# A change to a kernel

A Trainium2 kernel in raw Bass. Each change is traced through the code before it is run; then its result is given, and at the end why.

## The inputs

From the reference program:

~~~python
D_MODEL = 2048
BATCH = 1
SEQ = 256
DEPTH = 1
MLA_HEADS = 8
QK_NOPE = 128
QK_ROPE = 64
V_HEAD = 128
Q_LORA = 512
KV_LORA = 512
ROPE_THETA = 10000.0
SWA_Q_HEADS = 16
SWA_KV_HEADS = 2
SWA_GROUP = SWA_Q_HEADS // SWA_KV_HEADS
SWA_HEAD_DIM = 64
WINDOW = 128
BLOCK = 128
REL_BUCKETS = 32
REL_MAX_DIST = 128
MLP_HIDDEN = 4 * D_MODEL
EPS = 1e-6
MLA_WIDTH = MLA_HEADS * V_HEAD
SWA_WIDTH = SWA_Q_HEADS * SWA_HEAD_DIM
MIX_WIDTH = MLA_WIDTH + SWA_WIDTH
SWA_KV_WIDTH = SWA_KV_HEADS * SWA_HEAD_DIM
IN_WIDTH = Q_LORA + KV_LORA + QK_ROPE + SWA_WIDTH + 2 * SWA_KV_WIDTH
IN_SPLIT_POINTS = (
    Q_LORA,
    Q_LORA + KV_LORA,
    Q_LORA + KV_LORA + QK_ROPE,
    Q_LORA + KV_LORA + QK_ROPE + SWA_WIDTH,
    Q_LORA + KV_LORA + QK_ROPE + SWA_WIDTH + SWA_KV_WIDTH,
)
N_MEM = 256
D_MIX = D_MODEL
D_DELTA = D_MIX // 2
D_CONV = D_MIX - D_DELTA
DN_HEADS = 8
DN_HEAD_DIM = D_DELTA // DN_HEADS
DN_CONV_W = 4
DN_CHUNK = 64
CF_CONV_W = 31
XA_HEADS = 4
def setup_inputs(seed=0):
    out = dict(first_inputs(seed))
    for name, value in second_inputs(seed + 1).items():
        if name != "x":
            out[name + "_2"] = value
    return out
def setup_inputs(seed=0):
    import zlib
    import numpy as np
    out = dict(_drawn_inputs(seed))
    spreads = {}
    factors = {'q_a_norm': 6.762,
     'kv_a_norm': 4.733,
     'sinks': 5.742,
     'norm_mix_g_2': 3.559,
     'dn_norm_g_2': 8.0,
     'cf_dw_b_2': 3.141,
     'cf_ln_g_2': 19.651,
     'cf_ln_b_2': 19.602,
     'norm_xa_g_2': 8.0,
     'norm_mem_g_2': 8.0,
     'norm_mlp_g_2': 12.626,
     'norm_final_g_2': 8.004}
    for name, (base, spread) in spreads.items():
        noise = np.random.default_rng([zlib.crc32(name.encode()), seed]).standard_normal(out[name].shape)
        drawn = base * np.exp(spread * noise) if base else spread * noise
        out[name] = __import__('jax').numpy.asarray(drawn.astype(out[name].dtype))
    for name, factor in factors.items():
        out[name] = (out[name] * factor).astype(out[name].dtype)
    return out
~~~

## The kernel

This version passes the check below. Parts that the changes do not touch are left out, as marked.

~~~python
from contextlib import ExitStack
import numpy as np
import concourse.bass as bass
from concourse import mybir
P = 128
F32 = mybir.dt.float32
F32R = mybir.dt.float32r
BF16 = mybir.dt.bfloat16
I32 = mybir.dt.int32
ALU = mybir.AluOpType
ACT = mybir.ActivationFunctionType
AX = mybir.AxisListType.X
ADD, SUB, MUL, MAX, MIN = ALU.add, ALU.subtract, ALU.mult, ALU.max, ALU.min
NEG = -1.0e30
EPS = 1e-6
LOW = -87.0
D = 2048
KT = D // P
TWO_PI = 2.0 * np.pi
C1 = 6.28125
C2 = float(np.float32(np.round((TWO_PI - C1) * 2.0**22) / 2.0**22))
C3 = float(TWO_PI - C1 - C2)
MAGIC = 1.5 * 2.0**23
NW = 3
NR = 4
LEVELS = (1, 2, 4, 8, 16, 32, 64)
CONST_COLS = {}
# ... lines 28 to 48 left out
    at, cols = 0, []
# ... lines 50 to 55 left out
    def __init__(self, prog, name):
        self.prog, self.name, self.ops, self.seen = prog, name, [], {}
# ... lines 58 to 70 left out
def flat(ws):
    if ws is None:
        return
    if isinstance(ws, tuple) and len(ws) == 2 and isinstance(ws[0], str):
        yield ws
        return
    for w in ws:
        yield from flat(w)
class Prog:
    def __init__(self, nc):
        self.nc, self.count, self.owner = nc, {}, {}
        self.sync, self.pool, self.act, self.dve, self.pe = (
            Queue(self, n) for n in ("sync", "gpsimd", "scalar", "vector", "tensor"))
    def run(self, ctx):
        nc = self.nc
        sems = {n: ctx.enter_context(nc.semaphore(n)) for n in self.count}
        block = ctx.enter_context(nc.Block())
        def body(q):
            def emit(eng):
                for fn, sig, val in q.ops:
                    if fn is None:
                        eng.wait_ge(sems[sig], val)
                    elif sig is None:
                        fn(eng)
                    else:
                        fn(eng).then_inc(sems[sig], val)
            return emit
# ... lines 98 to 102 left out
class Stage:
    def __init__(self, p, name):
        self.p, self.name = p, name
    def act(self, out, in_, func, *w, **kw):
        return self.p.act.do(lambda e: e.activation(out, in_, func, **kw), w, self.name + "_a")
    def tt(self, out, a, b, op, *w):
        return self.p.dve.do(lambda e: e.tensor_tensor(out, a, b, op), w, self.name + "_v")
    def ptt(self, out, a, b, op, *w):
        return self.p.pool.do(lambda e: e.tensor_tensor(out, a, b, op), w, self.name + "_g")
    def ts(self, out, a, s1, op0, *w, s2=None, op1=None):
        if op1 is None:
            return self.p.dve.do(lambda e: e.tensor_scalar(out, a, s1, None, op0), w, self.name + "_v")
        return self.p.dve.do(lambda e: e.tensor_scalar(out, a, s1, s2, op0, op1), w, self.name + "_v")
    def stt(self, out, a, s, b, op0, op1, *w, accum_out=None):
        return self.p.dve.do(lambda e: e.scalar_tensor_tensor(out, a, s, b, op0, op1, accum_out=accum_out),
                             w, self.name + "_v")
    def red(self, out, a, op, *w):
        return self.p.dve.do(lambda e: e.tensor_reduce(out, a, AX, op), w, self.name + "_v")
    def copy(self, out, a, *w):
        return self.p.dve.do(lambda e: e.tensor_copy(out, a), w, self.name + "_v")
    def pred(self, out, mask, data, *w):
        return self.p.dve.do(lambda e: e.copy_predicated(out, mask, data), w, self.name + "_v")
    def recip(self, out, a, *w):
        return self.p.dve.do(lambda e: e.reciprocal(out, a), w, self.name + "_v")
    def vset(self, out, c, *w):
        return self.p.dve.do(lambda e: e.memset(out, c), w, self.name + "_v")
    def mm(self, out, l, r, *w, start=True, stop=True, sig=True):
        return self.p.pe.do(lambda e: e.matmul(out, l, r, start=start, stop=stop), w,
                            self.name + "_t" if sig else None)
    def tr(self, out, a, ident, *w, sig=True):
        return self.p.pe.do(lambda e: e.transpose(out, a, ident), w, self.name + "_t" if sig else None)
class Banks:
    def __init__(self, aps):
        self.aps, self.ready = aps, [(i, []) for i in range(len(aps))]
    def get(self):
        i, toks = self.ready.pop(0)
        return i, self.aps[i], toks
    def free(self, i, *toks):
        self.ready.append((i, list(toks)))
def rr(*gens):
    gens = list(gens)
    while gens:
        for g in list(gens):
            if next(g, "end") == "end":
                gens.remove(g)
        yield
def chain(*gens):
    for g in gens:
        yield from g
def one_step():
    yield
def build(nc, A, out):
    p = Prog(nc)
    base = -(-nc.sbuf_base // 64) * 64
    at = [base]
    def place(name, shape, dt, offset=None):
        n = int(np.prod(shape[1:])) * (2 if dt == BF16 else 4)
        if offset is None:
            offset = at[0]
            at[0] += -(-n // 64) * 64
        assert offset + n <= nc.sbuf_usable_end, (name, offset + n, nc.sbuf_usable_end)
        return nc.alloc_sbuf_tensor_at(name, shape, dt, offset=offset), offset
    Wt, _ = place("Wt", [P, NW, 2048], F32)
    WH, _ = place("WH", [P, NR, 1024], F32R)
    WL, _ = place("WL", [P, NR, 1024], F32R)
# ... lines 168 to 171 left out
    CST, _ = place("CST", [P, ncc], F32)
    COL1, _ = place("COL1", [P, 128], F32)
    COL2, _ = place("COL2", [P, 3], F32)
    DNW, _ = place("DNW", [P, 96], F32)
    CFW, _ = place("CFW", [P, 248], F32)
    IDB, _ = place("IDB", [P, P], BF16)
    RBB, _ = place("RBB", [P, 3, 64], BF16)
    SINK, _ = place("SINK", [P, 16], F32)
    ALOG, _ = place("ALOG", [P, 16], F32)
    CS, _ = place("CS", [P, 2, 2, 32], F32)
    SM, _ = place("SM", [P, 576], F32)
    JK, _ = place("JK", [P, 512], F32)
    ar0 = at[0]
    sm_at = [0]
    def small(n):
        a = SM[:, sm_at[0]:sm_at[0] + n]
        sm_at[0] += n
        assert sm_at[0] <= 576
        return a
    def arena(name, shape, off, dt=F32):
        return place(name, shape, dt, ar0 + off)[0]
    def inht(name, shape, off, dt=F32):
        return place(name, shape, dt, ht0 + off)[0]
    def inh(name, shape, off, dt=F32):
        return place(name, shape, dt, h0 + off)[0]
    def inxt(name, shape, off, dt=F32):
        return place(name, shape, dt, xt0 + off)[0]
    def cst(name):
        a, b = CONST_COLS[name]
        return CST[:, a:b]
    ps = [nc.alloc_psum_tensor(f"ps{i}", [P, 512], F32) for i in range(8)]
    G = [[ps[0], ps[1]], [ps[2], ps[3]]]
    banks = Banks([t[:, :] for t in ps[4:]])
    def dma(q, o, i, *w, sig):
        return q.do(lambda e: e.dma_start(o, i), w, sig, 16)
    plan, order = [], []
    def add_gemm(key, W, kts, chunks, segs=None):
        nk = kts[1] - kts[0]
        if segs is None:
            segs = [(ci, 0, nk) for ci in range(len(chunks))]
        seen, full = {}, []
        for ci, ka, kb in segs:
            first = ci not in seen
            seen[ci] = seen.get(ci, 0) + kb - ka
            full.append((ci, ka, kb, first, seen[ci] == nk))
            c0, w = chunks[ci]
            for k0 in range(kts[0] + ka, kts[0] + kb, 4):
                plan.append((W, k0, c0, w))
        order.append((key, chunks, full))
# ... lines 221 to 225 left out
    def pump():
        for g in list(bg):
            if next(g, "end") == "end":
                bg.remove(g)
    def finish_bg():
        while bg:
            pump()
# ... lines 233 to 235 left out
        W, k0, c0, w = plan[i]
# ... lines 237 to 258 left out
    st_g = Stage(p, "gemm")
    def gemm(key, X, xtok, evac):
        k, chunks, segs = order[state["gemm"]]
        assert k == key, (k, key)
        state["gemm"] += 1
        gset = {}
        for ci, ka, kb, first, last_seg in segs:
            c0, w = chunks[ci]
            if first:
                gset[ci] = state["gset"]
                state["gset"] ^= 1
            gs = gset[ci]
            tok = None
            for k2 in range(ka, kb, 2):
                i = state["half"]
                split_to(i + NR - 1)
                state["half"] += 1
                for kt in (k2, k2 + 1):
                    while xtok[kt] is None:
                        assert bg
                        pump()
                for kk in range(2):
                    kt = k2 + kk
                    wh, wl = (t[:, i % NR, kk * w:(kk + 1) * w] for t in (WH, WL))
                    start, stop = first and kt == ka, last_seg and kt == kb - 1
                    for tb in range(2):
                        o = G[gs][tb][:, 0:w]
                        xh, xl = X(0, kt)[:, tb * P:(tb + 1) * P], X(1, kt)[:, tb * P:(tb + 1) * P]
                        ready = (split_tok[i], xtok[kt], gfree[gs][tb] if start else None)
                        last = kk == 1 and tb == 1
                        st_g.mm(o, xh, wh, ready, start=start, stop=False, sig=False)
                        st_g.mm(o, xh, wl, start=False, stop=False, sig=False)
                        tok = st_g.mm(o, xl, wh, start=False, stop=stop, sig=last)
                pe_free[i] = tok
                pump()
            if last_seg:
                gfree[gs] = evac(ci, c0, w, [G[gs][tb][:, 0:w] for tb in range(2)], tok)
        return tok
    def cols(a, b):
        return [(c, min(512, b - c)) for c in range(a, b, 512)]
    up_chunks = [[(e * 1024, 512), (e * 1024 + 512, 512)] for e in range(8)]
    add_gemm("w_in", A["w_in"], (0, KT), [(1024, 512), (1536, 512), (2048, 320), (0, 512), (512, 512)])
    QKV = ["q0", "q1", "kv0", "kv1", "q2", "kv2", "kv3"]
    for key in QKV:
        c = 512 * int(key[-1])
        add_gemm(key, A["w_q_b" if key[0] == "q" else "w_kv_b"], (0, 4), [(c, 512)])
    add_gemm("w_out", A["w_out"], (0, KT), cols(0, D),
             [(0, 8, 16), (1, 8, 16), (0, 0, 8), (1, 0, 8), (2, 0, 16), (3, 0, 16)])
    def plan_mlp(tag, up, down):
        add_gemm(tag + "u0", up, (0, KT), up_chunks[0])
        for e in range(8):
            if e < 7:
                add_gemm(f"{tag}u{e + 1}", up, (0, KT), up_chunks[e + 1])
            add_gemm(f"{tag}d{e}", down, (8 * e, 8 * e + 8), cols(0, D))
    plan_mlp("m1", A["w_up"], A["w_down"])
# ... lines 314 to 318 left out
             [(0, 8, 16), (1, 8, 16), (0, 0, 8), (1, 0, 8), (2, 0, 16), (3, 0, 16)])
    add_gemm("xq", A["xa_wq_2"], (0, KT), cols(0, D))
    add_gemm("xo", A["xa_wo_2"], (0, KT), cols(0, D),
             [(0, 0, 12), (1, 0, 12), (0, 12, 16), (1, 12, 16), (2, 0, 16), (3, 0, 16)])
    plan_mlp("m2", A["mlp_w1_2"], A["mlp_w2_2"])
    c1 = CONST_COLS["le"][0]
    x_v = A["x"].rearrange("a (b p) n -> p (a b) n", p=P)
    q = p.sync
    GR = arena("GR", [112, P], 60416)
    GR2 = arena("GR2", [P, 3, P], 60928)
    PI = arena("PI", [P, 2 + 256], 62464, I32)
    RBF = arena("RBF", [P, 64], 63552)
    RB1 = arena("RB1", [P, 2, 64], 63808)
    PR = arena("PR", [2, P], 64320, I32)
    GR3 = arena("GR3", [3, P], 64832)
    GRA = arena("GRA", [16, P], 65344)
    PF = inht("PF", [P, 2 + 256], 29824)
    st0 = Stage(p, "prep")
    t_c = dma(q, CST[:, 0:c1], A["consts"][:, 0:c1], sig="ld_const")
    t_a = dma(q, GRA[:, :], A["attn_norm"].rearrange("(k p) -> k p", p=P), sig="ld_gain0")
    t_x = []
    def load_x(c):
        t_x.append(dma(q, H[:, :, c * 512:(c + 1) * 512], x_v[:, :, c * 512:(c + 1) * 512], sig=f"ld_x{c}"))
    load_x(0)
    load(0)
# ... lines 344 to 352 left out
    for name, n in rows:
        gcol[name] = 16 + r0
        r0 += n
    t_rows, t_misc, t_c2, t_late, t_rb = [], [], [], [], []
    t_z = st0.vset(RBF[:, :], 0.0)
    def gen_loads():
        dma(q, PR[0:2, :], A["positions"].rearrange("(b p) -> b p", p=P), sig="ld_misc")
# ... lines 360 to 377 left out
        yield
        dma(q, SINK[:, :], A["sinks"].partition_broadcast(P), sig="ld_late")
        dma(q, ALOG[:, 0:8], A["dn_a_log_2"].partition_broadcast(P), sig="ld_late")
        t_late.append(dma(q, ALOG[:, 8:16], A["dn_dt_bias_2"].partition_broadcast(P), sig="ld_late"))
        yield
        yield
    ident = cst("ident")
    def g1(name, kt):
        c = gcol[name] + kt
        return COL1[:, c:c + 1]
    bi, bk, bf = banks.get()
    t = st0.tr(bk[:, 0:16], GRA[:, :], ident[0:16, 0:16], bf, t_c, t_a)
    t_col0 = st0.copy(COL1[:, 0:16], bk[:, 0:16], t)
    banks.free(bi, t_col0)
    p.act.do(lambda e: e.preload_act_table_set("natural_log_exp_and_others"))
    t_cols, t_idb, t_rbb, t_pf = [], [], [], []
    def gen_prep():
        yield from gen_loads()
        bi, bk, bf = banks.get()
        st0.tr(bk[:, 0:112], GR[:, :], ident[0:112, 0:112], bf, t_rows, sig=False)
        st0.tr(bk[:, 112:208], GR2[0:96, 0, :], ident[0:96, 0:96], sig=False)
        st0.tr(bk[:, 208:332], GR2[0:124, 1, :], ident[0:124, 0:124], sig=False)
        t = st0.tr(bk[:, 332:456], GR2[0:124, 2, :], ident[0:124, 0:124])
        t_cols.extend([st0.copy(COL1[:, 16:128], bk[:, 0:112], t), st0.copy(DNW[:, :], bk[:, 112:208], t),
                       st0.copy(CFW[:, :], bk[:, 208:456], t)])
        banks.free(bi, t_cols)
        yield
        t_pr = st0.copy(GR3[0:2, :], PR[0:2, :], t_misc)
        t_pf.append(st0.copy(PF[:, 2:258], PI[:, 2:258], t_misc))
        t_idb.append(st0.copy(IDB[:, :], ident, t_c))
        a = st0.copy(RBB[:, 0, :], RBF[:, :], t_rb)
        b = st0.tt(RB1[:, 0, :], RBF[:, :], RBB[:, 0, :], SUB, a)
        yield
        bi, bk, bf = banks.get()
        t = st0.tr(bk[:, 0:3], GR3[0:3, :], ident[0:3, 0:3], t_pr, bf)
        a = st0.copy(RBB[:, 1, :], RB1[:, 0, :], b)
        b = st0.tt(RB1[:, 1, :], RB1[:, 0, :], RBB[:, 1, :], SUB, a)
        t_rbb.append(st0.copy(RBB[:, 2, :], RB1[:, 1, :], b))
        a = st0.copy(COL2[:, :], bk[:, 0:3], t)
        banks.free(bi, a)
        t_pf.append(st0.copy(PF[:, 0:2], COL2[:, 0:2], a))
        yield
    def gains(name):
        return t_col0 if name == "attn_norm" else t_cols
    def newton(st, r, x, t, scale, *w):
        a = st.ts(x, x, scale, MUL, w, s2=EPS, op1=ADD)
        b = st.stt(t, r, -0.5, r, MUL, MUL, w)
        b = st.tt(t, t, x, MUL, a, b)
        return st.stt(r, t, 1.5, r, ADD, MUL, b)
    jk = [None]
    def rsqrt_of(st, rs, ss, lv, scale, *w):
        a = st.act(lv, ss, ACT.Ln, w, t_c, scale=scale, bias=cst("eps"))
        a = st.act(rs, lv, ACT.Exp, a, scale=-0.5)
        return newton(st, rs, ss, lv, scale, a)
    def square_sum(st, src, dst, *w):
        jk[0] = st.act(JK[:, 0:src.shape[-1]], src, ACT.Square, w, jk[0], accum_out=dst)
        return jk[0]
    class Norm:
        def __init__(self, name, src, kts, gain, dst, done, row_gain=None, squared=False):
            self.st, self.src, self.kts, self.gain, self.dst, self.done = Stage(p, name), src, kts, gain, dst, done
            self.n, self.row_gain, self.squared = kts // 4, row_gain, squared
            self.sums = [small(2 * self.n).rearrange("p (b c) -> p b c", b=2) for _ in range(1 + (row_gain is not None))]
            self.ss, self.lv, self.rs, self.r1 = (small(2) for _ in range(4))
            self.sq, self.seen, self.tok = [], 0, None
        def chunk(self, c, toks, dfree=None):
# ... lines 443 to 476 left out
        def scale(self):
# ... lines 478 to 490 left out
            return a
        def ready(self):
            while self.tok is None:
                assert bg
                pump()
            return self.tok
    def h_chunk(tb, c):
        return H[:, tb, c * 512:(c + 1) * 512]
    def xt(part, kt):
        return XT[:, part, kt, :]
    def ht(part, kt):
        return HT[:, part, kt, :]
    def split2(st, hi, lo, src, *w):
        a = st.act(hi, src, ACT.Copy, *w)
        return st.tt(lo, src, hi.bitcast(F32), SUB, a, *w)
# ... lines 506 to 512 left out
    PC = arena("PC", [P, 2, 1024], 8192 - 8192)
    PS = arena("PS", [P, 2, 1344], 8192)
    BIAS = arena("BIAS", [P, 16, 2, P], 18944)
    CT = arena("CT", [P, 2, 8, 256], 35328, F32R)
    KD = arena("KD", [P, 2, 2, 2, 64], 51712)
    KRT = arena("KRT", [P, 256], 53760)
    RT = arena("RT", [P, 4, 256], 54784)
    TMP = arena("TMP", [P, 2, P], 58880)
    CC = inht("CC", [P, 64, 33], 16384, BF16)
    OH = inht("OH", [P, 64, 32], 20608, BF16)
    OHT = inht("OHT", [P, 2, 1024], 24704, BF16)
    ND = inht("ND", [P, 2, P], 28800)
    stb = Stage(p, "bias")
    t_bias = [None]
    def gen_angles():
        st = Stage(p, "rope0")
        ang, n, nh, nl, r, c = (RT[:, i // 2, (i % 2) * 128:(i % 2) * 128 + 64].rearrange("p (b k) -> p b k", b=2)
                                for i in range(6))
        for tb in range(2):
# ... lines 532 to 553 left out
    def gen_bias():
        st = stb
        a = st.ts(ND[:, 0, :], PF[:, 2:130], -1.0, MUL, t_pf, s2=PF[:, 0:1], op1=ADD)
        b = st.ts(ND[:, 1, :], PF[:, 2:130], -1.0, MUL, s2=PF[:, 1:2], op1=ADD)
        c = st.ts(TMP[:, 0, :], PF[:, 130:258], -1.0, MUL, s2=PF[:, 1:2], op1=ADD)
        b = st.pred(ND[:, 1, :], cst("ge").bitcast(I32), TMP[:, 0, :], b, c, t_c2)
        a = st.ts(ND[:, :, :], ND[:, :, :], 0.0, MAX, a, b)
        yield
        oht_free = None
        ends = [None, None]
        todo = [(blk, hf) for blk in range(2) for hf in range(2)]
        def above(k, *w):
            blk, hf = todo[k]
            nd = ND[:, blk, hf * 64:hf * 64 + 64].unsqueeze(2).to_broadcast([P, 64, 33])
            thr = cst("bounds").unsqueeze(1).to_broadcast([P, 64, 33])
            return st.tt(CC[:, :, :], nd, thr, ALU.is_ge, a, w)
        def onehot(c, free):
            return st.tt(OH[:, :, :], CC[:, :, 0:32], CC[:, :, 1:33], SUB, c, free)
        c = above(0)
        yield
        o = onehot(c, None)
        yield
        yield from gen_angles()
        for k, (blk, hf) in enumerate(todo):
            ev = []
            for g2 in range(2):
                bi, bk, bf = banks.get()
                bb = bk.bitcast(BF16)
                for g in range(8):
                    k0 = (g2 * 8 + g) * 4
                    t = st.tr(bb[:, g * P:(g + 1) * P], OH[:, k0:k0 + 4, :].rearrange("p k j -> p (k j)"),
                              IDB[:, :], o, bf, t_idb, sig=(g == 7))
                e = st.act(OHT[:, g2, :], bb, ACT.Copy, t, oht_free)
                ev.append(e)
                banks.free(bi, e)
            oh_free = t
            if k < 3:
                c = above(k + 1, o)
            yield
            for g2 in range(2):
                bi, bk, bf = banks.get()
                for g in range(8):
                    for part in range(3):
                        t = st.mm(bk[:, g * 64:(g + 1) * 64], OHT[:, g2, g * P:(g + 1) * P], RBB[:, part, :],
                                  ev[g2], bf, t_rbb, start=(part == 0), stop=(part == 2),
                                  sig=(g == 7 and part == 2))
                oht_free = t
                k0 = hf * 64 + g2 * 32
                dst = BIAS[:, :, blk, k0:k0 + 32].rearrange("p h k -> p k h")
                src = bk.rearrange("p (k h) -> p k h", h=16)
                if blk == 0:
                    e = st.tt(dst, src, cst("negq")[:, k0:k0 + 32].unsqueeze(2).to_broadcast([P, 32, 16]), ADD, t)
                else:
                    e = st.act(dst, src, ACT.Copy, t)
                banks.free(bi, e)
                ends[blk] = e
                if g2 == 0 and k < 3:
                    o = onehot(c, oh_free)
                yield
        t_bias[0] = ends
    tok_p = {}
    def ev_win(ci, c0, w, acc, tok):
        st = Stage(p, "evwin")
        res = []
        ci = (ci + 2) % 5
        for tb in range(2):
            dst = PC[:, tb, c0:c0 + w] if ci < 2 else PS[:, tb, c0 - 1024:c0 - 1024 + w]
            pre = n_in.ready()
            e = (st.act(dst, acc[tb], ACT.Copy, tok, pre, scale=n_in.rs[:, 0:1]) if tb == 0
                 else st.ts(dst, acc[tb], n_in.rs[:, 1:2], MUL, tok, pre))
# ... lines 624 to 628 left out
    tok_c = [[None] * 4, [None] * 4]
    n_c = [Norm(f"ln_c{ci}", lambda tb, c, o=512 * ci: PC[:, tb, o:o + 512], 4, nm,
                lambda part, kt, o=4 * ci: CT[:, part, o + kt, :], tok_c[ci])
           for ci, nm in enumerate(("q_a_norm", "kv_a_norm"))]
    Q = inht("Q", [P, 2, 1536], 0)
    KV = inht("KV", [P, 2, 2048], 12288)
    st2 = Stage(p, "rope")
    st3 = Stage(p, "swa")
    QST = inh("QST", [P, 8, 256], 0)
    KTD = inh("KTD", [P, 2, 256], 8192)
    PTS2 = [[inh(f"PTS0{i}", [P, 2, 3, P], 10240 + 3072 * i) for i in range(2)],
            [arena("PTS10", [P, 2, 3, P], 68096), inht("PTS11", [P, 2, 3, P], 28672)]]
    S = arena("S", [P, 2, 2, 4, P], 59904)
    t_win = [None]
    tok_q, tok_kv = {}, {}
    t_kr, t_swa = [None], [None]
    def rope(x1, x2, nh, *w):
        c, sn = (CS[:, i, :, :].unsqueeze(2).to_broadcast([P, 2, nh, 32]) for i in range(2))
        t = [RT[:, i, 0:64 * nh].rearrange("p (b h k) -> p b h k", b=2, h=nh) for i in range(4)]
        a = [st2.tt(t[0], x1, c, MUL, w, t_cs[0]), st2.tt(t[1], x2, sn, MUL),
             st2.tt(t[2], x2, c, MUL), st2.tt(t[3], x1, sn, MUL)]
        st2.tt(x1, t[0], t[1], SUB, a)
        return st2.tt(x2, t[2], t[3], ADD, a)
    def gen_swa():
        st = st3
        while (4, 1) not in tok_p or n_in.tok is None:
            yield
        hfree = [tok_x, n_in.sq]
        kr = PS[:, :, 0:64].unsqueeze(2)
        r = rope(kr[:, :, :, 0:32], kr[:, :, :, 32:64], 1, tok_p[(2, 0)], tok_p[(2, 1)])
        yield
        bi, bk, bf = banks.get()
        for tb in range(2):
            t = st.tr(bk[0:64, tb * P:(tb + 1) * P], PS[:, tb, 0:64], ident, r, bf)
        t_kr[0] = st.copy(KRT[0:64, :], bk[0:64, 0:256], t)
        banks.free(bi, t_kr[0])
        yield
        kc = []
        for tb in range(2):
            for g in range(2):
                src = PS[:, tb, 1088 + 64 * g:1152 + 64 * g].unsqueeze(1).to_broadcast([P, 2, 64])
                kc.append(st.copy(KD[:, tb, g, :, :], src, tok_p[(4, 0)], tok_p[(4, 1)]))
        bi, bk, bf = banks.get()
        for g in range(2):
            for tb in range(2):
                t = st.tr(bk[:, g * 256 + tb * P:g * 256 + (tb + 1) * P],
                          KD[:, tb, g, :, :].rearrange("p a d -> p (a d)"), ident, kc, bf)
        t_k = st.act(KTD[:, :, :].rearrange("p g t -> p (g t)"), bk, ACT.Copy, t, hfree)
        banks.free(bi, t_k)
        yield
        t_q = {}
        for pr in range(4):
            bi, bk, bf = banks.get()
            for i in range(2):
                for tb in range(2):
                    c = 64 + 128 * (2 * pr + i)
                    t = st.tr(bk[:, i * 256 + tb * P:i * 256 + (tb + 1) * P], PS[:, tb, c:c + 128], ident, bf,
                              [tok_p[(ci, tb)] for ci in (2, 3, 4)])
            t_q[pr] = st.act(QST[:, 2 * pr:2 * pr + 2, :].rearrange("p a t -> p (a t)"), bk, ACT.Copy, t, hfree)
            banks.free(bi, t_q[pr])
            if pr % 2:
                yield
        for _ in rr(swa_heads(0, t_q, t_k), swa_heads(1, t_q, t_k)):
            yield
        t_swa[0] = [tok_y[13], tok_y[15]]
    def swa_heads(par, t_q, t_k):
        st = Stage(p, f"swa{par}")
        mx, ms, es, sm_, rd = (small(8) for _ in range(5))
        s_free = pt_free = t_free = None
        PTS = PTS2[par]
        spare = [t_cols, t_rbb, t_pf, t_col0, t_bias[0], [n_in.sq, tok_x]]
        if par:
            for _ in range(4):
                yield
        sb = S[:, par, :, :, :]
        v = sb.rearrange("p b h k -> p (b h) k")
        for hg in (par, par + 2):
            g = hg // 2
            ready = []
            for i in range(4):
                h = 4 * hg + i
                pb, tile = (h % 2) * 64, h // 2
                bi, bk, bf = banks.get()
                q0 = QST[pb:pb + 64, tile, :]
                kk = KTD[pb:pb + 64, g, :]
                st.mm(bk[:, 0:128], q0[:, 0:128], kk[:, 0:128], t_q[tile // 2], t_k, bf, sig=False)
                t = st.mm(bk[:, 128:384], q0[:, 128:256], kk[:, 0:256])
                a = st.stt(sb[:, 0, i, :], bk[:, 0:128], 0.125, BIAS[:, h, 0, :], MUL, ADD, t, spare, s_free)
                b = st.stt(sb[:, 1, i, :], bk[:, 128:256], 0.125, BIAS[:, h, 1, :], MUL, ADD)
                c = st.stt(TMP[:, par, :], bk[:, 256:384], 0.125, BIAS[:, h, 1, :], MUL, ADD, t_free)
                t_free = d = st.pred(sb[:, 1, i, :], cst("ge").bitcast(I32), TMP[:, par, :], b, c)
                banks.free(bi, c)
                ready += [a, d]
                if i % 2:
                    yield
            sk = SINK[:, 4 * hg:4 * hg + 4].unsqueeze(1).to_broadcast([P, 2, 4])
            m3 = mx.rearrange("p (b h) -> p b h", b=2)
            a = st.red(mx, v, MAX, ready)
            a = st.tt(m3, m3, sk, MAX, a, t_late)
            c = st.tt(ms.rearrange("p (b h) -> p b h", b=2), sk, m3, SUB, a)
            b = st.ts(mx, mx, -1.0, MUL, a)
            yield
            e2 = st.act(es, ms, ACT.Exp, c)
            e1 = []
            for i in range(8):
                e1.append(st.act(v[:, i, :], v[:, i, :], ACT.Exp, b, bias=mx[:, i:i + 1], accum_out=sm_[:, i:i + 1]))
                if i % 4 == 3:
                    yield
            d = st.tt(sm_, sm_, es, ADD, e1, e2)
            d = st.recip(rd, sm_, d)
            n = st.tt(v, v, rd.unsqueeze(2).to_broadcast([P, 8, P]), MUL, d)
            yield
            yield
            ev = []
            for tb in range(2):
                bi, bk, bf = banks.get()
                for i in range(4):
                    t = st.tr(bk[:, i * P:(i + 1) * P], sb[:, tb, i, :], ident, n, bf, sig=(i == 3))
                for i in range(2):
                    bv = bk[:, 256 * i:256 * i + 256].rearrange("p (h q) -> p h q", h=2)
                    if tb == 0:
                        ev.append(st.act(PTS[i][:, :, 0, :], bv, ACT.Copy, t, pt_free, spare))
                    else:
                        for j, mk in ((1, "gt"), (2, "le")):
                            ev.append(st.tt(PTS[i][:, :, j, :], bv, cst(mk).unsqueeze(1).to_broadcast([P, 2, P]), MUL, t,
                                            pt_free, spare))
                banks.free(bi, ev)
            s_free = t
            yield
            while t_win[0] is None:
                yield
            bi, bk, bf = banks.get()
            for i in range(4):
                h = 4 * hg + i
                pb = (h % 2) * 64
                o = bk[pb:pb + 64, (i // 2) * 256:(i // 2) * 256 + 256]
                v0, v1 = (PS[:, tb, 1216 + 64 * g:1280 + 64 * g] for tb in range(2))
                st.mm(o, v0, PTS[i // 2][:, i % 2, 0:2, :].rearrange("p a q -> p (a q)"), ev, bf, stop=False, sig=False)
                t = st.mm(o[:, 128:256], v1, PTS[i // 2][:, i % 2, 2, :], start=False)
            pt_free = t
            kt = 8 + 2 * hg
            hi, lo = (XT[:, part, kt:kt + 2, :].rearrange("p a t -> p (a t)") for part in range(2))
            tok_y[kt] = tok_y[kt + 1] = split2(st, hi, lo, bk, t, t_win)
# ... lines 772 to 774 left out
    def gen_rope(c):
        yield
        h0 = (0, 2, 5)[c]
        nh = (2, 3, 3)[c]
        qv = Q[:, :, 192 * h0:192 * (h0 + nh)].rearrange("p b (h d) -> p b h d", h=nh)
        t_rope[c] = rope(qv[:, :, :, 128:160], qv[:, :, :, 160:192], nh, tok_q[c], t_kr[0])
        yield
    t_rope = [None] * 3
    def ev_tok(key):
        st = Stage(p, "ev" + key)
        c, isq = int(key[-1]), key[0] == "q"
        dst, norm = (Q, n_c[0]) if isq else (KV, n_c[1])
        def evac(ci, c0, w, acc, tok):
            res = []
            while not isq and t_bias[0] is None:
                pump()
            w_ = [tok, t_bias[0] if not isq else None, norm.ready()]
            for tb in range(2):
                d = dst[:, tb, c0:c0 + w]
                res.append(st.act(d, acc[tb], ACT.Copy, w_, scale=norm.rs[:, 0:1]) if tb == 0
                           else st.ts(d, acc[tb], norm.rs[:, 1:2], MUL, w_))
            (tok_q if isq else tok_kv)[c] = res
            if isq:
                bg.insert(0, gen_rope(c))
            return res
        return evac
# ... lines 801 to 804 left out
    SC = float((128 + 64) ** -0.5)
    a0 = CONST_COLS["zero"][0]
    begun = [False] * 8
    def gen_mla(h):
        st = Stage(p, f"mla{h % 6}")
        u = h % 6
        B = HB[u]
        mx, nm, sm_, rd = (small(2) for _ in range(4))
        hq = (0, 0, 1, 1, 1, 2, 2, 2)[h]
        while (t_swa[0] is None or h // 2 not in tok_kv or t_rope[hq] is None or (h and not begun[h - 1])
               or (h >= 6 and hb_free[u] is None)):
            yield
        last = [t_swa[0], n_c[0].tok, n_c[1].tok, tok_c, hb_free[u]]
        tq, tkv = [tok_q[(192 * h) // 512], tok_q[hq]], tok_kv[h // 2]
        bi, bk, bf = banks.get()
        for tb in range(2):
            st.tr(bk[:, tb * P:(tb + 1) * P], Q[:, tb, 192 * h:192 * h + 128], ident, bf, tq, sig=False)
        for tb in range(2):
            t = st.tr(bk[0:64, 256 + tb * P:256 + (tb + 1) * P], Q[:, tb, 192 * h + 128:192 * h + 192], ident,
                      t_rope[hq], sig=(tb == 1))
        e1 = st.act(B["QN"][:, :], bk[:, 0:256], ACT.Copy, t, last)
        e3 = st.act(B["QR"][0:64, :], bk[0:64, 256:512], ACT.Copy, t, last)
        banks.free(bi, e3)
        bi, bk, bf = banks.get()
        for tb in range(2):
            t = st.tr(bk[:, tb * P:(tb + 1) * P], KV[:, tb, 256 * h:256 * h + 128], ident, tkv, bf, sig=(tb == 1))
        e2 = st.copy(B["KN"][:, :], bk[:, 0:256], t, last)
        banks.free(bi, e2)
        yield
        begun[h] = True
        bi, bk, bf = banks.get()
        for o, qs, ks in ((bk[:, 0:128], 0, 128), (bk[:, 128:384], 128, 256)):
            st.mm(o, B["QN"][:, qs:qs + 128], B["KN"][:, 0:ks], e1, e2, bf, stop=False, sig=False)
            t = st.mm(o, B["QR"][0:64, qs:qs + 128], KRT[0:64, 0:ks], e3, t_kr[0], start=False)
        pp = B["PP"]
        a = st.stt(pp[:, 0:128], bk[:, 0:128], SC, cst("negq"), MUL, ADD, t, last)
        b = st.stt(pp[:, 128:384], bk[:, 128:384], SC, CST[:, a0:a0 + 256], MUL, ADD)
        banks.free(bi, b)
        a = st.red(mx[:, 0:1], pp[:, 0:128], MAX, a)
        b = st.red(mx[:, 1:2], pp[:, 128:384], MAX, b)
        c = st.ts(nm, mx, -1.0, MUL, a, b)
        yield
        a = st.act(pp[:, 0:128], pp[:, 0:128], ACT.Exp, c, bias=nm[:, 0:1], accum_out=sm_[:, 0:1])
        b = st.act(pp[:, 128:384], pp[:, 128:384], ACT.Exp, bias=nm[:, 1:2], accum_out=sm_[:, 1:2])
        yield
        c = st.recip(rd, sm_, a, b)
        a = st.ts(pp[:, 0:128], pp[:, 0:128], rd[:, 0:1], MUL, c)
        b = st.ts(pp[:, 128:384], pp[:, 128:384], rd[:, 1:2], MUL, c)
        yield
        bi, bk, bf = banks.get()
        for j in range(3):
            t = st.tr(bk[:, j * P:(j + 1) * P], pp[:, j * P:(j + 1) * P], ident, a, b, bf, sig=(j == 2))
        e = st.act(B["PT"][:, :], bk[:, 0:384], ACT.Copy, t, last)
        banks.free(bi, e)
        yield
        bi, bk, bf = banks.get()
        v0, v1 = (KV[:, tb, 256 * h + 128:256 * h + 256] for tb in range(2))
        st.mm(bk[:, 0:256], v0, B["PT"][:, 0:256], e, bf, stop=False, sig=False)
        t = st.mm(bk[:, 128:256], v1, B["PT"][:, 256:384], start=False)
        hb_free[u] = t
        tok_y[h] = split2(st, XT[:, 0, h, :], XT[:, 1, h, :], bk[:, 0:256], t, t_win)
        banks.free(bi, tok_y[h])
        yield
    bg.append(chain(gen_prep(), gen_bias(), gen_swa()))
    t_win[0] = gemm("w_in", xt, tok_x, ev_win)
    for key in QKV:
        if key == "q2":
            bg.extend(gen_mla(i) for i in range(8))
        gemm(key, lambda part, kt, o=0 if key[0] == "q" else 4: CT[:, part, o + kt, :],
             tok_c[0 if key[0] == "q" else 1], ev_tok(key))
    while t_swa[0] is None:
        pump()
    t_hx = dma(p.sync, H[:, :, :], x_v, t_swa[0], sig="ld_x")
    def ev_h(name, norm=None, scaled=None):
        st = Stage(p, name)
        def evac(ci, c0, w, acc, tok):
            res = []
            for tb in range(2):
                d = H[:, tb, c0:c0 + w]
                if scaled is None:
                    res.append(st.tt(d, d, acc[tb], ADD, tok, t_hx))
                else:
                    res.append(st.stt(d, d, scaled.r1[:, tb:tb + 1], acc[tb], MUL, ADD, tok, scaled.tok))
            if norm is not None:
                bg.append(norm.chunk(ci, list(res)))
            return res
        return evac
    def next_norm(name, gain, dst, **kw):
        done = [None] * KT
        return Norm(name, h_chunk, KT, gain, dst, done, **kw)
    n_m1 = next_norm("lnm1", "mlp_norm", ht, squared=True)
    t_wo = gemm("w_out", xt, tok_y, ev_h("evwo", n_m1))
    def mlp(tag, norm, X, HB_, ev_last):
        U = arena(f"U{tag}", [P, 3, 2, 512], 16384)
# ... lines 899 to 902 left out
        st = Stage(p, f"hid{tag}")
        n = [0]
        def hid(part, b, kt):
            return HB_[:, part, 8 * b + kt, :]
# ... lines 907 to 925 left out
            def evac(ci, c0, w, acc, tok):
                u = n[0] % 3
                n[0] += 1
                toks, res = [], []
                for tb in range(2):
                    r = st.act(U[:, u, tb, :], acc[tb], ACT.Relu, tok, u_free[u], norm.ready(),
                               scale=norm.r1[:, tb:tb + 1])
                    s = st.stt(U2[:, u, tb, :], acc[tb], 0.0, U[:, u, tb, :], MAX, MUL, r, u_free[u])
                    toks.append(s)
                    res.append(s)
                bg.append(turn(u, e, ci, toks, free))
                return res
# ... lines 938 to 946 left out
    MEM = arena("MEM", [P, 2, D], 40960)
    FN = arena("FN", [P, D], 0)
# ... lines 949 to 957 left out
    GA = arena("GA", [P, 2, 1024], 0)
    CP = arena("CP", [P, 8, 286], 8256)
    GE = arena("GE", [P, 2, 512], 17408)
    AC = arena("AC", [P, 8, 256], 21504)
    QB = arena("QB", [P, 2, 512], 0)
    QC = arena("QC", [P, 4, 259], 4096)
    QA = [arena("QA0", [P, 4, 256], 17408), arena("QA1", [P, 4, 256], 59392)]
    QE = [arena("QE0", [P, 4, 256], 29696), arena("QE1", [P, 4, 256], 54272)]
    QE2 = arena("QE2", [P, 2, 512], 29696)
    PRD = [arena(f"PRD{i}", [P, 4, 256], 63488 + 4096 * i) for i in range(2)]
    KTn = arena("KTn", [P, 8, 256], 33792)
    QTn = arena("QTn", [P, 8, 256], 41984)
    VT = arena("VT", [P, 2, 8, P], 50176)
    ZZ = arena("ZZ", [P, 2, 1024], 0)
    Z = [ZZ[:, :, 512 * i:512 * i + 512] for i in range(2)]
    XS = [inht(f"XS{i}", [P, 8, P], (i // 4) * 16384 + (i % 4) * 4096) for i in range(8)]
    E0 = arena("E0", [P, 8, P], 17408)
    LNA = arena("LNA", [P, 8, 256], 8256)
    LNR = arena("LNR", [P, 256], 58368)
    KVS = arena("KVS", [P, 2, 512], 29696)
    BA = small(32).rearrange("p (b c) -> p b c", b=2)
# ... lines 979 to 986 left out
    free = {"ge": None, "qe2": None, "qb": None, "qc": None, "qa": qa_free, "qe": qe_free}
# ... lines 988 to 1016 left out
        def add(u, g, a):
            cs = slice(4 * g, 4 * g + 4)
            u_free[u] = stc.tt(AC[:, cs, :], AC[:, cs, :], PRD[u][:, :, :], ADD, a, t_conv[cs])
            t_conv[cs] = [u_free[u]] * 4
# ... lines 1021 to 1034 left out
    def g_at(name):
        return gcol[name]
    def qkv(kind, c, e, n):
        st = stq
        u, v = (0, 1, 0, 1, 0, 1)[n], (0, 1, 0, 1, 0, 0)[n]
        A_, E_ = QA[u], QE[v]
# ... lines 1041 to 1106 left out
        def put(tb, o, x, *w):
            return (stm.act(o, x, ACT.Copy, w, scale=n_mix.rs[:, 0:1]) if tb == 0
                    else stm.ts(o, x, n_mix.rs[:, 1:2], MUL, w))
        for tb in range(2):
# ... lines 1111 to 1138 left out
    def memx_all():
        n_mem.ready()
        return memx, n_mem.tok
    def start_conv():
        t = stm.vset(QC[:, :, 0:3], 0.0, free["qc"])
        t_pad2[0] = t
        bg.append(chain(conv31(), gen_ln()))
        yield
    kx, vx = (nc.dram_tensor(n, [2 * P, D], F32).ap().rearrange("(b p) n -> p b n", p=P) for n in ("kx", "vx"))
    def gates():
        st = Stage(p, "gates")
# ... lines 1150 to 1167 left out
        bi, bk, bf = banks.get()
# ... lines 1169 to 1181 left out
        st = Stage(p, "cln")
        fl = lambda t: t[:, :, :].rearrange("p c t -> p (c t)")
        bi, bk, bf = banks.get()
# ... lines 1185 to 1191 left out
        bi, bk, bf = banks.get()
# ... lines 1193 to 1236 left out
    def gen_delta():
        st = Stage(p, "delta")
        be, gv, gc, eg, nbeg = (GT[n] for n in ("be", "gv", "gc", "eg", "nbeg"))
        DT, AT, QK, M, MT, BT, KB0, KB1 = XS
        PP, KB = E0, [KB0, KB1]
        s1_tok = [None, None]
        prev = [t_mixg, t_gt, tok_k, tok_qn, tok_v, qa_free, qe_free]
        def h3(bk):
            return bk.rearrange("p (h c) -> p h c", h=4)
        def bc(v, n=8):
            return v.unsqueeze(2).to_broadcast([P, n, P])
        def mk(name, n=8):
            return cst(name).unsqueeze(1).to_broadcast([P, n, P])
        def decay(b, *w):
            return st.tt(M[:, :, :], bc(gv[:, b, :]), mk("le"), MUL, w)
# ... lines 1252 to 1423 left out
        st = Stage(p, f"out{b}")
# ... lines 1425 to 1448 left out
        st = Stage(p, "turn_o")
# ... lines 1450 to 1462 left out
    ZT = arena("ZT", [P, 2, 512], 59392)
    def sigm_steps(st, o, x, *w):
        t = st.act(o, x, ACT.Abs, *w)
        t = st.act(o, o, ACT.Exp, t, scale=-1.0)
        t = st.act(o, o, ACT.Ln, t, bias=cst("ones")[:, 0:1])
        yield
        t = st.stt(o, x, 0.0, o, MIN, SUB, t)
        yield
        return st.act(o, o, ACT.Exp, t)
    def gen_z():
        st = Stage(p, "silu_z")
        for _ in range(8):
            yield
        for b in range(2):
            for i in range(2):
                a = yield from sigm_steps(st, ZT[:, i, :], Z[i][:, b, :], tok_z[i], t_zs[(i, 0)] if b else None)
                yield
                t_zs[(i, b)] = st.tt(Z[i][:, b, :], Z[i][:, b, :], ZT[:, i, :], MUL, a)
                yield
# ... lines 1482 to 1487 left out
    def ev_spill(dst, name, toks):
        def evac(ci, c0, w, acc, tok):
            res = [st_kv.act(KVS[:, 0, :], acc[0], ACT.Copy, tok, t_st[0], free["qe"], scale=n_mem.rs[:, 0:1]),
                   st_kv.ts(KVS[:, 1, :], acc[1], n_mem.rs[:, 1:2], MUL, tok, t_st[0], free["qe"])]
            t_st[0] = dma(p.sync, dst[:, :, c0:c0 + w], KVS[:, :, :], res, sig=name)
            toks[ci] = t_st[0]
            return res
        return evac
# ... lines 1496 to 1500 left out
    XV = arena("XV", [P, 2, D], 0)
    XKT = arena("XKT", [P, KT, 256], 16384)
    XKB = arena("XKB", [P, 2, D], 32768)
# ... lines 1504 to 1511 left out
        for _ in range(8):
# ... lines 1513 to 1529 left out
    QX = arena("QX", [P, 2, 2, 512], 32768)
    QXT = arena("QXT", [P, 2, 4, 256], 40960)
    PX = arena("PX", [P, 2, 2, 256], 49152)
    PXT = arena("PXT", [P, 2, 2, 256], 53248)
# ... lines 1534 to 1536 left out
    XSC = float(512.0 ** -0.5)
    def head(h, e):
        st = stx
        u = h % 2
        mx, sm_, rd = small(2), small(2), small(2)
# ... lines 1542 to 1554 left out
        bi, bk, bf = banks.get()
        for tb in range(2):
# ... lines 1557 to 1570 left out
        bi, bk, bf = banks.get()
# ... lines 1572 to 1591 left out
    def ev_xq(ci, c0, w, acc, tok):
        u = ci % 2
        assert None not in t_xk
        tok = [tok, n_xa.ready(), xkb_free[0]]
        res = [stx.act(QX[:, u, 0, :], acc[0], ACT.Copy, tok, qx_free[u], scale=n_xa.rs[:, 0:1]),
               stx.ts(QX[:, u, 1, :], acc[1], n_xa.rs[:, 1:2], MUL, tok, qx_free[u])]
        bg.append(head(ci, res))
        return res
# ... lines 1600 to 1602 left out
    FG = arena("FG", [P, D], 0)
    t_fg = dma(p.sync, FG[:, :], A["norm_final_g_2"].partition_broadcast(P), t_xo, sig="ld_fg")
    FO = arena("FO", [P, 2, D], 40960)
# ... lines 1606 to 1608 left out
        def __init__(self):
            self.sums, self.sq = small(8).rearrange("p (b c) -> p b c", b=2), []
            self.toks = [[None] * 4, [None] * 4]
        def __call__(self, ci, c0, w, acc, tok):
            res = []
            for tb in range(2):
                d = H[:, tb, c0:c0 + w]
                r = st_l.tt(d, d, acc[tb], ADD, tok)
                self.sq.append(square_sum(st_l, d, self.sums[:, tb, ci:ci + 1], r))
                res.append(r)
            for tb in range(2):
                self.toks[tb][ci] = st_l.tt(FO[:, tb, c0:c0 + w], H[:, tb, c0:c0 + w], FG[:, c0:c0 + w], MUL, res,
                                            t_xo, t_fg)
            return res
# ... lines 1623 to 1630 left out
        for tb in range(2):
# ... lines 1632 to 1644 left out
NAMES = ["x", "positions", "rel_bias", "attn_norm", "w_in", "q_a_norm", "w_q_b", "kv_a_norm", "w_kv_b", "sinks",
# ... lines 1646 to 1649 left out
LAYERED = {"x", "rel_bias", "final_norm", "mem_2", "norm_final_g_2"}
def kernel(**inputs):
# ... lines 1652 to 1661 left out
    for name, a in arrays.items():
        aps[name[3:]] = nc.dram_tensor(name, a.shape, mybir.dt.from_np(a.dtype), kind="ExternalInput").ap()
    out = nc.dram_tensor("out_0", (1, 256, D), F32, kind="ExternalOutput").ap()
# ... lines 1665 to 1668 left out
~~~

## The check

Each version is built for the chip and then run in the instruction-level simulator with its race detector on. The run must end, and the outputs must be finite and agree with the reference within bounds. A version can fail by a data race, a semaphore race, a deadlock, NaN or inf, wrong values, a read of memory that it has not written, or a refusal by the build. The simulator fills memory that was never written with NaN and refuses most reads of bytes that still belong to an earlier tile.

## Change 1, to the kernel above

~~~diff
--- before.py
+++ after.py
@@ -298,7 +298,7 @@
         return [(c, min(512, b - c)) for c in range(a, b, 512)]
     up_chunks = [[(e * 1024, 512), (e * 1024 + 512, 512)] for e in range(8)]
     add_gemm("w_in", A["w_in"], (0, KT), [(1024, 512), (1536, 512), (2048, 320), (0, 512), (512, 512)])
-    QKV = ["q0", "q1", "kv0", "kv1", "q2", "kv2", "kv3"]
+    QKV = ["q0", "q1", "q2", "kv0", "kv1", "kv2", "kv3"]
     for key in QKV:
         c = 512 * int(key[-1])
         add_gemm(key, A["w_q_b" if key[0] == "q" else "w_kv_b"], (0, 4), [(c, 512)])
@@ -328,6 +328,7 @@
     GR2 = arena("GR2", [P, 3, P], 60928)
     PI = arena("PI", [P, 2 + 256], 62464, I32)
     RBF = arena("RBF", [P, 64], 63552)
+    RBP = inht("RBP", [P, 64], 30976)
     RB1 = arena("RB1", [P, 2, 64], 63808)
     PR = arena("PR", [2, P], 64320, I32)
     GR3 = arena("GR3", [3, P], 64832)
@@ -405,8 +406,10 @@
         t_pr = st0.copy(GR3[0:2, :], PR[0:2, :], t_misc)
         t_pf.append(st0.copy(PF[:, 2:258], PI[:, 2:258], t_misc))
         t_idb.append(st0.copy(IDB[:, :], ident, t_c))
-        a = st0.copy(RBB[:, 0, :], RBF[:, :], t_rb)
-        b = st0.tt(RB1[:, 0, :], RBF[:, :], RBB[:, 0, :], SUB, a)
+        a = [st0.copy(RBP[:, :].rearrange("p (g o i) -> p g o i", o=2, i=2)[:, :, odd, :],
+                      RBF[:, :].rearrange("p (g i o) -> p g i o", i=2, o=2)[:, :, :, odd], t_rb) for odd in range(2)]
+        a = st0.copy(RBB[:, 0, :], RBP[:, :], a)
+        b = st0.tt(RB1[:, 0, :], RBP[:, :], RBB[:, 0, :], SUB, a)
         yield
         bi, bk, bf = banks.get()
         t = st0.tr(bk[:, 0:3], GR3[0:3, :], ident[0:3, 0:3], t_pr, bf)
@@ -638,7 +641,7 @@
     KTD = inh("KTD", [P, 2, 256], 8192)
     PTS2 = [[inh(f"PTS0{i}", [P, 2, 3, P], 10240 + 3072 * i) for i in range(2)],
             [arena("PTS10", [P, 2, 3, P], 68096), inht("PTS11", [P, 2, 3, P], 28672)]]
-    S = arena("S", [P, 2, 2, 4, P], 59904)
+    S = arena("S", [P, 2, 2, 2, 2, P], 59904)
     t_win = [None]
     tok_q, tok_kv = {}, {}
     t_kr, t_swa = [None], [None]
@@ -688,44 +691,62 @@
             banks.free(bi, t_q[pr])
             if pr % 2:
                 yield
+        for odd in range(2):
+            t_sink.append(st.copy(SINK2.rearrange("p (g o i) -> p g o i", o=2, i=2)[:, :, odd, :],
+                                  SINK[:, :].rearrange("p (g i o) -> p g i o", i=2, o=2)[:, :, :, odd], t_late))
         for _ in rr(swa_heads(0, t_q, t_k), swa_heads(1, t_q, t_k)):
             yield
         t_swa[0] = [tok_y[13], tok_y[15]]
+    SINK2, t_sink = small(16), []
     def swa_heads(par, t_q, t_k):
         st = Stage(p, f"swa{par}")
         mx, ms, es, sm_, rd = (small(8) for _ in range(5))
-        s_free = pt_free = t_free = None
+        s_free = pt_free = None
         PTS = PTS2[par]
         spare = [t_cols, t_rbb, t_pf, t_col0, t_bias[0], [n_in.sq, tok_x]]
         if par:
-            for _ in range(4):
-                yield
-        sb = S[:, par, :, :, :]
-        v = sb.rearrange("p b h k -> p (b h) k")
+            for _ in range(3):
+                yield
+        sb = S[:, par, :, :, :, :]
+        v = sb.rearrange("p o i b k -> p (o i b) k")
         for hg in (par, par + 2):
             g = hg // 2
-            ready = []
-            for i in range(4):
-                h = 4 * hg + i
-                pb, tile = (h % 2) * 64, h // 2
-                bi, bk, bf = banks.get()
-                q0 = QST[pb:pb + 64, tile, :]
-                kk = KTD[pb:pb + 64, g, :]
-                st.mm(bk[:, 0:128], q0[:, 0:128], kk[:, 0:128], t_q[tile // 2], t_k, bf, sig=False)
-                t = st.mm(bk[:, 128:384], q0[:, 128:256], kk[:, 0:256])
-                a = st.stt(sb[:, 0, i, :], bk[:, 0:128], 0.125, BIAS[:, h, 0, :], MUL, ADD, t, spare, s_free)
-                b = st.stt(sb[:, 1, i, :], bk[:, 128:256], 0.125, BIAS[:, h, 1, :], MUL, ADD)
-                c = st.stt(TMP[:, par, :], bk[:, 256:384], 0.125, BIAS[:, h, 1, :], MUL, ADD, t_free)
-                t_free = d = st.pred(sb[:, 1, i, :], cst("ge").bitcast(I32), TMP[:, par, :], b, c)
-                banks.free(bi, c)
-                ready += [a, d]
-                if i % 2:
-                    yield
-            sk = SINK[:, 4 * hg:4 * hg + 4].unsqueeze(1).to_broadcast([P, 2, 4])
-            m3 = mx.rearrange("p (b h) -> p b h", b=2)
-            a = st.red(mx, v, MAX, ready)
-            a = st.tt(m3, m3, sk, MAX, a, t_late)
-            c = st.tt(ms.rearrange("p (b h) -> p b h", b=2), sk, m3, SUB, a)
+            ge2 = cst("ge").bitcast(I32).unsqueeze(1).to_broadcast([P, 2, P])
+            def scores(odd):
+                (b0, k0, f0), (b1, k1, f1) = banks.get(), banks.get()
+                for i in range(2):
+                    pb, tile = odd * 64, 2 * hg + i
+                    q0 = QST[pb:pb + 64, tile, :]
+                    kk = KTD[pb:pb + 64, g, :]
+                    for o, qs, ks in ((k0[:, 2 * i * P:(2 * i + 1) * P], 0, 0),
+                                      (k0[:, (2 * i + 1) * P:(2 * i + 2) * P], 1, 0),
+                                      (k1[:, i * P:(i + 1) * P], 1, 1)):
+                        t = st.mm(o, q0[:, qs * P:(qs + 1) * P], kk[:, ks * P:(ks + 1) * P], t_q[tile // 2], t_k,
+                                  f0, f1, sig=(i == 1 and ks == 1))
+                c = st.act(sb[:, odd, :, :, :].rearrange("p i b k -> p (i b k)"), k0, ACT.Copy, t, spare, s_free)
+                banks.free(b0, c)
+                return b1, k1, t, c
+            def masked(odd, b1, k1, t, c):
+                d = st.pred(sb[:, odd, :, 1, :], ge2, k1[:, 0:256].rearrange("p (h k) -> p h k", h=2), c, t)
+                banks.free(b1, d)
+                o = sb[:, odd, :, :, :].rearrange("p i b k -> p (i b k)")
+                bias = BIAS[:, 4 * hg + 2 * odd:4 * hg + 2 * odd + 2, :, :].rearrange("p i b k -> p (i b k)")
+                return st.stt(o, o, 0.125, bias, MUL, ADD, d, t_bias[0])
+            def largest(odd, d):
+                return st.red(mx[:, 4 * odd:4 * odd + 4], v[:, 4 * odd:4 * odd + 4, :], MAX, d)
+            sc = scores(0)
+            yield
+            d = masked(0, *sc)
+            sc = scores(1)
+            yield
+            e, d = d, masked(1, *sc)
+            top = [largest(0, e)]
+            yield
+            top.append(largest(1, d))
+            sk = SINK2[:, 4 * hg:4 * hg + 4].unsqueeze(2).to_broadcast([P, 4, 2])
+            m3 = mx.rearrange("p (h b) -> p h b", b=2)
+            a = st.tt(m3, m3, sk, MAX, top, t_sink)
+            c = st.tt(ms.rearrange("p (h b) -> p h b", b=2), sk, m3, SUB, a)
             b = st.ts(mx, mx, -1.0, MUL, a)
             yield
             e2 = st.act(es, ms, ACT.Exp, c)
@@ -738,12 +759,11 @@
             d = st.recip(rd, sm_, d)
             n = st.tt(v, v, rd.unsqueeze(2).to_broadcast([P, 8, P]), MUL, d)
             yield
-            yield
             ev = []
             for tb in range(2):
                 bi, bk, bf = banks.get()
                 for i in range(4):
-                    t = st.tr(bk[:, i * P:(i + 1) * P], sb[:, tb, i, :], ident, n, bf, sig=(i == 3))
+                    t = st.tr(bk[:, i * P:(i + 1) * P], sb[:, i % 2, i // 2, tb, :], ident, n, bf, sig=(i == 3))
                 for i in range(2):
                     bv = bk[:, 256 * i:256 * i + 256].rearrange("p (h q) -> p h q", h=2)
                     if tb == 0:
@@ -868,7 +888,7 @@
     bg.append(chain(gen_prep(), gen_bias(), gen_swa()))
     t_win[0] = gemm("w_in", xt, tok_x, ev_win)
     for key in QKV:
-        if key == "q2":
+        if key == "kv1":
             bg.extend(gen_mla(i) for i in range(8))
         gemm(key, lambda part, kt, o=0 if key[0] == "q" else 4: CT[:, part, o + kt, :],
              tok_c[0 if key[0] == "q" else 1], ev_tok(key))
~~~

### Trace

1. The hunks in order.
 - `QKV` moves q2 ahead of kv0.
 - `RBP` is new, 64 floats in HT at 30976.
 - `gen_prep` permutes RBF into RBP, and RBB/RB1 read RBP.
 - `S` gets shape [P,2,2,2,2,P].
 - `gen_swa` fills `SINK2` (16 columns of SM) and `t_sink`.
 - `swa_heads` takes two banks per head parity, evacuates through ACT, then selects, then adds the bias. It reduces per parity, uses (o i b) order, and delays par 1 by 3 yields.
 - One yield goes, and the transposes index `sb[:, i % 2, i // 2, tb, :]`.
 - The `gen_mla` generators enter before kv1.

2. QKV. Both the plan (`for key in QKV: ... add_gemm`) and the consumer loop walk the same list, so `assert k == key` holds. q2 reads CT half 0 with `tok_c[0]`. Its evac writes Q columns 1024..1535, inside HT bytes 0..12287. The bias scratch starts at 16384, so an earlier q2 meets no live scratch. kv0 still pumps until `t_bias[0]` is set and waits on it.

3. Rope and MLA. Does `gen_rope(2)` read Q too early? It covers heads 5..7, whose rope columns start at 960+128=1088, all in q2, and it waits `tok_q[2]`. In `rope`, RT is used only by DVE ops, each subtract waiting on the four products. `gen_mla` is added after kv0 and still tests `h // 2 not in tok_kv` and `t_rope[hq] is None`, so head 2 waits for kv1 and head 7 for kv3. HB's placement is left out. MLA formerly began with q2, kv2 and kv3 still reading both CT halves; it now begins with kv1..kv3 to go, which read only the second half.

4. RBP bytes. 30976+256=31232, under HT's 32768 (2·16·256·4). ND ends at 29824 and PF at 29824+1032=30856, so neither meets RBP. PTS11 spans 28672..31743 and does cover RBP. Could a probability write land before RBP is read? RBP is read by the RBB copy and the RB1 subtract. The subtract feeds `RBB[:, 1]`, the second subtract and `t_rbb`. The RBB copy is also waited on by the subtract. PTS writes wait `spare`, which holds `t_rbb`. That dependency chain closes it.

5. RBP values. The matmul gives `bk.rearrange("p (k h)", h=16)`, so 64 columns are 4 keys by 16 heads. For odd=0, destination 4g+0+i takes source 4g+2i; for odd=1, destination 4g+2+i takes 4g+2i+1. Each four becomes heads 0,2,1,3 and never crosses a 16-column key block. Both copies together write all 64 columns, and the RBB copy waits on list `a`. RBF's own readers wait `t_rb`. No column is unwritten.

6. S size. 2·2·2·2·128·4 = 8192 bytes, the same as before, 59904..68095, ending where PTS10 starts. GR, GR2, PI, RBF, RB1, PR, GR3 and GRA lie beneath it. The first writer is now ACT: `ST.act(...)` in `scores` waits `spare`, which covers t_cols, t_rbb, t_pf, t_col0 and the bias end. The RBF readers are upstream of `t_rbb`. DVE writes S only after `c`. The old wait moved engines and was not lost.

7. Scores, hg=0, odd=0. Heads 0 and 2: tile=2·0+i, partitions 0..63. k0 receives i0b0, i0b1, i1b0, i1b1 in four 128-column blocks; k1 receives the two diagonal blocks in columns 0..255. Odd=1: partitions 64..127, heads 1 and 3. Last trip hg=3, odd=1, i=1: tile 7, head 15, `t_q[3]`, g=1. `sig` fires on the sixth matmul only. The Trainium skill states that matmuls complete in program order, so `t` covers all six. Each output is a closed group, so a `start` clearing bits in its bank spoils no open sum. The skill's PSUM page also warns against different row tiles writing one bank together: both heads of a call share one row tile, and a reused bank waits `f0`, `f1`.

8. Bank supply. Can `banks.get()` meet an empty list? The pool has 4. `scores` takes two, returns b0, and holds b1 over one yield. With par 0 holding one, par 1 finds three. `masked(0)` returns b1 before `scores(1)` asks. At worst one is held by the other parity while two are taken. MLA starts only after `t_swa[0]`. Every printed token comes from an already traced operation, so these additions form no cycle.

9. Evacuation and selection. ACT reads k0 while DVE reads k1, separate banks, each after `t`. `pred` has one PSUM input (k1), an SBUF mask with step 0, and waits `c`; its output is [P,2,128]. `stt` waits `d` and `t_bias[0]`, includes the ACT-written half of BIAS, and adds BIAS rows 4hg+2odd+i, which step 5 gives as head 4hg+2i+odd. Scaling after selection equals selection after scaling, because both old alternatives used `BIAS[:, h, 1, :]`. b1 is freed on `d`, after its only read.

10. Reuse on the second hg. S writes wait `s_free`, the last transpose. mx is overwritten by DVE after DVE already waited `e1`, which read it as bias; ms was drained through `e2` at the same wait. No stale read appears.

11. Maxima and sinks. `e, d = d, masked(1, *sc)` evaluates the old d first, so `largest(0, e)` waits the right add. mx index is 4o+2i+b; `m3` as (h b) pairs with SINK2 position 4hg+2o+i. SINK2 copies wait `t_late`; the max waits `t_sink`. Both copies fill 16 columns before the heads run. Exp uses the same index for v, mx and sm_, and es matches.

12. Transposes. For i=0..3 the index gives parity i%2 and pair i//2, hence head 4hg+i, natural order again for PTS and PV. Each waits `n`, which normalises all eight blocks. The deleted yields change tracing only.

13. SM growth. `small(16)` adds 16 to a pool asserted at 576. Printed calls include 80 for SWA, 64 for MLA, 32 for BA and 8 for the end; others are left out, so the total cannot be formed. It remains the residual risk of refusal.

14. Forecast: no fault is found. The riskiest new access is ACT's write of S over the preparation scratch, closed by `spare` in `scores`; the permutations agree across bias, sink and transpose. A pass is expected.

Verdict before the run: it passes the check (chance of passing: 84 in 100).

### Result

The version passed the check. It also gave the right result on a Trainium2 chip.

## Why change 1 passed

A near version failed with a data race:

~~~text
PsumBankConflict: PSUM bank conflict (core 0): PE WRITE(ps5) and the earlier PE WRITE(ps5) both use PSUM bank 5, partitions 0-31, and nothing orders them: the earlier instruction is PE instruction #701 and engine PE is only synchronized with PE instructions through #684. PSUM collision: two Tensor Engine matmuls from different row tiles (stationary operands at SBUF partitions 0 and 64, tiling mode 64x128) write the same PSUM bank quadrant (partitions 0-127 and 0-127) without ordering. The PE array runs different row tiles of one tiling mode concurrently; on trn2 this is NRT error 1004 (PSUM_COLLISION) at 4 or more fp32 columns per matmul and silently wrong sums at 1-2 columns.
[cut]
~~~

From that version to this one (the hunks that bear on the fault; 5 others are left out):

~~~diff
--- before.py
+++ after.py
@@ -699,36 +706,46 @@
         spare = [t_cols, t_rbb, t_pf, t_col0, t_bias[0], [n_in.sq, tok_x]]
         if par:
-            for _ in range(4):
-                yield
-        sb = S[:, par, :, :, :]
-        v = sb.rearrange("p b h k -> p (b h) k")
+            for _ in range(3):
+                yield
+        sb = S[:, par, :, :, :, :]
+        v = sb.rearrange("p o i b k -> p (o i b) k")
         for hg in (par, par + 2):
             g = hg // 2
-            own = [banks.get() for _ in range(3)]
-            for i in range(4):
-                h = 4 * hg + i
-                pb, tile = (h % 2) * 64, h // 2
-                q0 = QST[pb:pb + 64, tile, :]
-                kk = KTD[pb:pb + 64, g, :]
-                for j, (qs, ks) in enumerate(((0, 0), (1, 0), (1, 1))):
-                    t = st.mm(own[j][1][:, i * P:(i + 1) * P], q0[:, qs * P:(qs + 1) * P], kk[:, ks * P:(ks + 1) * P],
-                              t_q[tile // 2], t_k, own[j][2], sig=(i == 3))
-            h4 = slice(4 * hg, 4 * hg + 4)
-            s0, s1, s2 = (o[1].rearrange("p (h k) -> p h k", h=4) for o in own)
-            c = st.act(sb[:, 1, :, :], s1, ACT.Copy, t, spare, s_free)
-            a = st.stt(sb[:, 0, :, :], s0, 0.125, BIAS[:, h4, 0, :], MUL, ADD, t, spare, s_free)
-            banks.free(own[0][0], a)
-            banks.free(own[1][0], c)
-            yield
-            d = st.pred(sb[:, 1, :, :], cst("ge").bitcast(I32).unsqueeze(1).to_broadcast([P, 4, P]), s2, c, t)
-            banks.free(own[2][0], d)
-            b = st.stt(sb[:, 1, :, :], sb[:, 1, :, :], 0.125, BIAS[:, h4, 1, :], MUL, ADD, d)
-            ready = [a, b]
-            yield
-            sk = SINK[:, 4 * hg:4 * hg + 4].unsqueeze(1).to_broadcast([P, 2, 4])
-            m3 = mx.rearrange("p (b h) -> p b h", b=2)
-            a = st.red(mx, v, MAX, ready)
-            a = st.tt(m3, m3, sk, MAX, a, t_late)
-            c = st.tt(ms.rearrange("p (b h) -> p b h", b=2), sk, m3, SUB, a)
+            ge2 = cst("ge").bitcast(I32).unsqueeze(1).to_broadcast([P, 2, P])
+            def scores(odd):
+                (b0, k0, f0), (b1, k1, f1) = banks.get(), banks.get()
+                for i in range(2):
+                    pb, tile = odd * 64, 2 * hg + i
+                    q0 = QST[pb:pb + 64, tile, :]
+                    kk = KTD[pb:pb + 64, g, :]
+                    for o, qs, ks in ((k0[:, 2 * i * P:(2 * i + 1) * P], 0, 0),
+                                      (k0[:, (2 * i + 1) * P:(2 * i + 2) * P], 1, 0),
+                                      (k1[:, i * P:(i + 1) * P], 1, 1)):
+                        t = st.mm(o, q0[:, qs * P:(qs + 1) * P], kk[:, ks * P:(ks + 1) * P], t_q[tile // 2], t_k,
+                                  f0, f1, sig=(i == 1 and ks == 1))
+                c = st.act(sb[:, odd, :, :, :].rearrange("p i b k -> p (i b k)"), k0, ACT.Copy, t, spare, s_free)
+                banks.free(b0, c)
+                return b1, k1, t, c
+            def masked(odd, b1, k1, t, c):
+                d = st.pred(sb[:, odd, :, 1, :], ge2, k1[:, 0:256].rearrange("p (h k) -> p h k", h=2), c, t)
+                banks.free(b1, d)
+                o = sb[:, odd, :, :, :].rearrange("p i b k -> p (i b k)")
+                bias = BIAS[:, 4 * hg + 2 * odd:4 * hg + 2 * odd + 2, :, :].rearrange("p i b k -> p (i b k)")
+                return st.stt(o, o, 0.125, bias, MUL, ADD, d, t_bias[0])
+            def largest(odd, d):
+                return st.red(mx[:, 4 * odd:4 * odd + 4], v[:, 4 * odd:4 * odd + 4, :], MAX, d)
+            sc = scores(0)
+            yield
+            d = masked(0, *sc)
+            sc = scores(1)
+            yield
+            e, d = d, masked(1, *sc)
+            top = [largest(0, e)]
+            yield
+            top.append(largest(1, d))
+            sk = SINK2[:, 4 * hg:4 * hg + 4].unsqueeze(2).to_broadcast([P, 4, 2])
+            m3 = mx.rearrange("p (h b) -> p h b", b=2)
+            a = st.tt(m3, m3, sk, MAX, top, t_sink)
+            c = st.tt(ms.rearrange("p (h b) -> p h b", b=2), sk, m3, SUB, a)
             b = st.ts(mx, mx, -1.0, MUL, a)
             yield
~~~

The place that could most easily break is the score matmuls' PSUM placement. Even heads have operands at SBUF partition 0 and odd heads at 64 (`pb, tile = odd * 64, 2 * hg + i`), so they are different row tiles. `scores(odd)` takes its own pair of banks and writes only heads of one parity there. The next user of a bank waits `f0, f1`: the ACT copy for k0, and the `pred` select for k1. Each of those waited on the matmuls.

The near version looped `for i in range(4)` with `pb = (h % 2) * 64` into the same three banks `own[j]`. Consecutive heads thus wrote different row tiles into one bank with no wait between them. Its message says this: stationary operands at partitions 0 and 64, both writing ps5, unordered. It gives #701 as the earlier of the two instructions and no number for the later; the pair is likely two adjacent heads of one `own[j]`.

The rule is in the message and the PSUM skill page: different row tiles must not write one bank quadrant together. Grouping by parity comes with the order (o i b) in `S`, and the RBP and SINK2 permutations and the transposes' `sb[:, i % 2, i // 2, tb, :]` follow it consistently.

The trace in hindsight. The forecast was right. Step 7 decided it: "both heads of a call share one row tile, and a reused bank waits `f0`, `f1`". Its cited in-order completion of matmuls does not by itself cover different row tiles; the same-parity grouping does.

Step 12 is loose in "The deleted yields change tracing only": the diff removes one yield after `n`, replaces others in the score loop and drops one of par's four delays, and yields set the order in which the code queues instructions and takes banks. Step 14 ranks the S write as riskiest; the near run shows the bank sharing was.

Step 13's doubt, SM space, rested on left-out lines; the build settles it. Step 3 left HB's placement open; the pass found no race there.

To carry over. When score matmuls of several heads are packed into one PSUM bank, check the start partition of each operand: heads at partitions 0 and 64 are different row tiles and, in one tiling mode, need separate banks or quadrants, or a wait or an explicit drain between them.
